# A change to a kernel

A Trainium2 kernel in Tile for eight cores. Each change is traced through the code before it is run; then its result is given, and at the end why.

## The inputs

From the reference program:

~~~python
D_MODEL = 1024
BATCH = 1
SEQ = 512
DEPTH = 1
CHUNK = 64
MEM_LEN = 256
HEAD_DIM = 64
SB_HEADS = 8
SB_WIDTH = SB_HEADS * HEAD_DIM
POOL_WINDOWS = (2, 4, 8, 16)
POOL_GROUPS = 4
POOL_GROUP_DIM = 64
POOL_WIDTH = POOL_GROUPS * POOL_GROUP_DIM
X_HEADS = 4
X_WIDTH = X_HEADS * HEAD_DIM
N_BRANCH = 3
IN_COLS = 3 * SB_WIDTH + POOL_WIDTH + X_WIDTH + N_BRANCH * D_MODEL
Q_BLOCK = 128
N_GROUPS = 4
EXPERTS_PER_GROUP = 4
N_EXPERTS = N_GROUPS * EXPERTS_PER_GROUP
TOP_K = 2
EXPERT_FF = 512
EPS = 1e-6
kernel_name = "stickbreak_pool_memxattn_hiermoe_trunk"
_drawn_inputs = setup_float32
def setup_float32(seed: int = 0) -> dict:
    key = jax.random.key(0)
    ks = jax.random.split(key, 24)
    f = jnp.float32
    L, D = DEPTH, D_MODEL
    def nrm(k, shape, fan_in):
        return jax.random.normal(k, shape, f) * (fan_in ** -0.5)
    def gain(k, shape):
        return 1.0 + 0.02 * jax.random.normal(k, shape, f)
    return {
        "x": jax.random.normal(ks[0], (BATCH, SEQ, D), f),
        "mem": jax.random.normal(ks[1], (BATCH, MEM_LEN, D), f),
        "norm_mix": gain(ks[2], (L, D)),
        "norm_mem": gain(ks[3], (L, D)),
        "w_in": nrm(ks[4], (L, D, IN_COLS), D),
        "w_pool": nrm(ks[5], (L, POOL_GROUPS, POOL_GROUP_DIM, POOL_GROUP_DIM), POOL_GROUP_DIM),
        "pool_scale": gain(ks[6], (L, POOL_WIDTH)),
        "w_kv_mem": nrm(ks[7], (L, D, 2 * X_WIDTH), D),
        "w_up_sb": nrm(ks[8], (L, SB_WIDTH, D), SB_WIDTH),
        "w_up_pool": nrm(ks[9], (L, POOL_WIDTH, D), POOL_WIDTH),
        "w_up_x": nrm(ks[10], (L, X_WIDTH, D), X_WIDTH),
        "w_out": nrm(ks[11], (L, D, D), D),
        "norm_ffn": gain(ks[12], (L, D)),
        "w_group": nrm(ks[13], (L, D, N_GROUPS), D),
        "b_group": 0.01 * jax.random.normal(ks[14], (L, N_GROUPS), f),
        "w_router": nrm(ks[15], (L, D, N_EXPERTS), D),
        "b_router": 0.01 * jax.random.normal(ks[16], (L, N_EXPERTS), f),
        "w_gate": nrm(ks[17], (L, N_EXPERTS, D, EXPERT_FF), D),
        "w_up": nrm(ks[18], (L, N_EXPERTS, D, EXPERT_FF), D),
        "w_down": nrm(ks[19], (L, N_EXPERTS, EXPERT_FF, D), EXPERT_FF),
        "norm_final": gain(ks[20], (D,)),
    }
def setup_float32(seed=0):
    import zlib
    import numpy as np
    out = dict(_drawn_inputs(seed))
    spreads = {}
    factors = {'norm_mix': 2.848,
     'norm_mem': 8.0,
     'pool_scale': 11.289,
     'b_group': 35.248,
     'b_router': 52.688,
     'norm_final': 8.689,
     'norm_ffn': 8.0}
    for name, (base, spread) in spreads.items():
        noise = np.random.default_rng([zlib.crc32(name.encode()), seed]).standard_normal(out[name].shape)
        drawn = base * np.exp(spread * noise) if base else spread * noise
        out[name] = __import__('jax').numpy.asarray(drawn.astype(out[name].dtype))
    for name, factor in factors.items():
        out[name] = (out[name] * factor).astype(out[name].dtype)
    return out
def setup_inputs():
    return {k: jnp.asarray(v).astype(jnp.bfloat16) for k, v in setup_float32(0).items()}
~~~

## The kernel

This version passes the check below. Parts that the changes do not touch are left out, as marked.

~~~python
import numpy as np
import ml_dtypes
import concourse.bass as bass
from concourse import mybir
from concourse.libnrt import PhysicalAddress, get_dma_mask_from_physical, logical_to_physical_core_id
F16 = mybir.dt.float16
BF = mybir.dt.bfloat16
F32 = mybir.dt.float32
I32 = mybir.dt.int32
AF = mybir.ActivationFunctionType
OP = mybir.AluOpType
AX = mybir.AxisListType
ET = mybir.EngineType
EPS = 1e-6
D = 1024
CAP = 112
def input_shard_spec():
    e = (None, ("core_a", "core_b", "hbm"), None, None)
    return {"w_gate": e, "w_up": e, "w_down": e}
def _consts(nc):
    i = np.arange(128)
    eye = np.eye(128, dtype=np.float32)
# ... lines 23 to 25 left out
    before = ((i[:, None] < j[None, :]) & (i[:, None] < 64)).astype(np.float32)
    iota1 = np.broadcast_to(i[None, :] + 1, (128, 128)).astype(np.float32)
# ... lines 28 to 44 left out
def peer(arm, src, dst):
    a, b = (logical_to_physical_core_id(arm.logical - arm.logical % 8 + r, arm.node_id_4) for r in (src, dst))
    to = PhysicalAddress.from_phys(b, node_id=arm.node_id_4)
    return to, get_dma_mask_from_physical(a, b)
def kernel(tc, ins, outs):
# ... lines 50 to 52 left out
    pe, act, dve, pool, sp = nc.tensor, nc.scalar, nc.vector, nc.gpsimd, nc.sync
    d_bf, d_16, d_32, d_band = _consts(nc)
    with tc.sbuf_pool(name="sb", bufs=1) as sb, tc.sbuf_pool(name="wk", bufs=3) as wk, \
            tc.psum_pool(name="ps", bufs=8) as pp:
        def T(shape, dt, name, **kw):
            return sb.tile(shape, dt, name=name, **kw)
        def W(shape, dt, name, **kw):
            return wk.tile(shape, dt, name=name, tag=kw.pop("tag", name), **kw)
        def P(name, shape=(128, 512), dt=F32):
            return pp.tile(list(shape), dt, name=name, tag="bank")
        LNEXP = "natural_log_exp_and_others"
# ... lines 64 to 66 left out
        par_pe, par_dve = pe.partition_id() % 2, dve.partition_id() % 2
# ... lines 68 to 77 left out
        ident, before, onesb, iota1 = (cbf[:, k * 128:(k + 1) * 128] for k in range(4))
        ntri, nones, strict, ident16, negm = (c16[:, k * 128:(k + 1) * 128] for k in range(5))
        identf, halves = c32[:, 0:128], c32[:, 128:256]
        wqk = T([128, 8, 2, 64], BF, "wqk")
# ... lines 82 to 86 left out
        sp.dma_start(out=wvu[:, :, 0:64], in_=w_in[:, bass.ds(pid * 64 + 1024, 64)].rearrange(kp, p=128))
        sp.dma_start(out=wvu[:, :, 64:96], in_=w_in[:, bass.ds(pid * 32 + 1536, 32)].rearrange(kp, p=128))
# ... lines 89 to 95 left out
        sp.dma_start(out=wkx[:], in_=w_kv[:, bass.ds(half * 64, 64)].rearrange(kp, p=128))
        sp.dma_start(out=wqx[:], in_=w_in[:, bass.ds(half * 64 + 1792, 64)].rearrange(kp, p=128))
        sp.dma_start(out=wvx[:], in_=w_kv[:, bass.ds(half * 64 + 256, 64)].rearrange(kp, p=128))
        for s in range(2):
            sp.dma_start(out=wg[:, 4 * s:4 * s + 4, :],
                         in_=w_in[512 * s:512 * s + 512, bass.ds(pid * 384 + 2048, 384)].rearrange(kp, p=128))
        sp.dma_start(out=c16[:], in_=d_16[:, :])
        band = T([128, 304], F16, "band")
        sp.dma_start(out=band[:], in_=d_band[bass.ds(pid, 1), :, :].rearrange("o p f -> (o p) f"))
        wpl = T([128, 2, D], BF, "wpl")
        sp.dma_start(out=wpl[:], in_=ins["w_up_pool"][0].rearrange(kp, p=128))
        wpool = T([32, 8, 64], BF, "wpool")
        sp.dma_start(out=wpool[:], in_=ins["w_pool"][0].rearrange("g (s p) o -> p (g s) o", p=32))
        wsb = T([128, 4, D], BF, "wsb")
        wxm = T([128, 2, D], BF, "wxm")
        w_sb = ins["w_up_sb"][0].rearrange(kp, p=128)
        sp.dma_start(out=wsb[:, 0:2, :], in_=w_sb[:, 0:2, :])
        sp.dma_start(out=rows[32:40, :], in_=ins["norm_ffn"][0].rearrange("(k p) -> k p", p=128))
        sp.dma_start(out=wsb[:, 2:4, :], in_=w_sb[:, 2:4, :])
        sp.dma_start(out=rows[40:42, :], in_=ins["pool_scale"][0].rearrange("(k p) -> k p", p=128))
        sp.dma_start(out=wxm[:], in_=ins["w_up_x"][0].rearrange(kp, p=128))
        wo = T([128, 8, D], BF, "wo")
        wo_v = ins["w_out"][0].rearrange(kp, p=128)
# ... lines 119 to 122 left out
        brow = T([64, 20], BF, "brow")
        eg = T([128, 2, 8, 512], BF, "eg")
        eu = T([128, 2, 8, 512], BF, "eu")
        ed = T([128, 2, 4, D], BF, "ed")
        def half_row(tile, src, h):
            return tile[64 * h:64 * h + 64, :], src[512 * h:512 * h + 512].partition_broadcast(64)
        small = [(c32[:], d_32[:, :]), (cbf[:, 128:512], d_bf[:, 128:512])]
        small += [(xres[64 * h:64 * h + 64, :], x[bass.ds(pid * 64, 64), 512 * h:512 * h + 512]) for h in range(2)]
        small += [(wr[:, :, 4:20], ins["w_router"][0].rearrange(kp, p=128)), (wr[:, :, 0:4], ins["w_group"][0].rearrange(kp, p=128))]
        small += [half_row(g2b, ins["norm_ffn"][0], h) for h in range(2)]
        small += [(brow[:, 0:4], ins["b_group"][0].partition_broadcast(64)), (brow[:, 4:20], ins["b_router"][0].partition_broadcast(64))]
        small += [half_row(g3b, ins["norm_final"], h) for h in range(2)]
        def load_wo(n, after=None):
            held(sp.dma_start(out=wo[:, 2 * n:2 * n + 2, :], in_=wo_v[:, 2 * n:2 * n + 2, :]), after)
        def load_up(e, t, w, after=None, parts=range(2)):
            for s in parts:
                ks = slice(4 * s, 4 * s + 4)
                held(sp.dma_start(out=t[:, e, ks], in_=ins[w][0, e].rearrange(kp, p=128)[:, ks]), after)
        def load_down(e, after=None):
            for s in range(2):
                ks = slice(2 * s, 2 * s + 2)
                held(sp.dma_start(out=ed[:, e, ks], in_=ins["w_down"][0, e].rearrange(kp, p=128)[:, ks]), after)
        def held(dma, after):
            if after is not None:
                tc.add_manual_dep(dma.ins, after.ins.name,
                                  mybir.DependencyInfo(mybir.DependencyClass.Sync, mybir.DependencyReason.DATA),
                                  reason="leave the DMA rings to the exchange")
        for n in range(3):
            load_wo(n)
            for o, i in small[2 * n:2 * n + 2] if n < 2 else ():
                sp.dma_start(out=o, in_=i)
        epsc = T([128, 1], F32, "epsc")
        onesf = T([128, 128], F32, "onesf")
        osb = T([64, 8, 64], F16, "osb")
        oxa = T([64, 8, 64], F16, "oxa")
        zz = T([128, 512], BF, "zz")
        ident2 = T([128, 128], BF, "ident2")
        dve.memset(epsc[:], EPS)
        dve.memset(zz[:], 0.0)
        dve.memset(onesf[:], 1.0)
        pool.memset(oxa[:], 0.0)
        def warm(n, m=128):
            wp = P("wp", (128, 512))
            for _ in range(n):
                pe.matmul(wp[0:m, :], lhsT=zz[:, 0:m], rhs=zz[:], start=True, stop=True)
        gc = T([128, 32], F32, "gc")
        gcq = T([128, 8, 2], F32, "gcq")
        def column_gains(row, n, lo):
            gps = P("gps", (128, 32), BF)
            pe.transpose(gps[:, 0:n], rows[row:row + n, :], ident[row:row + n, row:row + n])
            dve.tensor_copy(gc[:, lo:lo + n], gps[:, 0:n])
        def gains(lo, sh):
            return gc[:, lo:lo + 8].unsqueeze(2).to_broadcast([128, 8, sh])
        d_all = T([32, 8, 2, 64], F16, "d_all")
        o_sb = T([128, 8, 64], F16, "o_sb")
        o_xa = T([128, 8, 64], F16, "o_xa")
        g_all = T([128, 8, 3, 64], F32, "g_all")
        h_all = T([128, 8, 512], BF, "h_all")
        q_all = T([64, 8, 2], F32, "q_all")
        mb = T([128, 8, 2], BF, "mb")
        r_all = [T([128, 8, n], BF, f"r_all{u}") for u, n in enumerate((256, 128, 128))]
        f_all = h_all
        shared = [d_all, o_sb, o_xa, g_all, h_all, q_all, mb] + r_all
        with tc.collective(replica_groups=[list(range(8))], shared_outs=[s[:] for s in shared], sems=15) as cc, \
                tc.manual_schedule(engines={ET.PE, ET.Activation, ET.DVE, ET.Pool, ET.SP}):
            sems = list(cc.sems)
            def exchange(dst, src, acquire, n=1, **kw):
                s = sems.pop(0)
                inc = 0
                if n == 1:
                    dst, src = [dst], [src]
                for a, b in zip(dst, src):
                    inc += cc.remote_dma_broadcast_einops(a, b, remote_sem=s, **kw)
                cc.wait_inc(s, inc, acquire=[acquire])
            class Norm:
                def __init__(self, tiles, nm):
                    n = len(tiles)
                    self.tiles, self.n, self.nm = tiles, n, nm
                    self.T = T([128, 8, n * 128], BF, f"T_{nm}")
                    self.ssq = T([128, n], F32, f"ssq_{nm}")
                    self.rst = T([128, n], F32, f"rst_{nm}")
                    self.rr = T([128, n * 128], F32, f"rr_{nm}")
                def transpose(self, t):
                    tp = P("tp", (128, 8, 128), BF)
                    for k in range(8):
                        pe.transpose(tp[:, k, :], self.tiles[t][:, k * 128:(k + 1) * 128], ident)
                    dve.tensor_copy(self.T[:, :, t * 128:(t + 1) * 128], tp[:])
                def square(self, t):
                    junk = W([128, D], BF, "junk", tag="f")
                    act.activation(junk[:], self.tiles[t][:], AF.Square, accum_out=self.ssq[:, t:t + 1])
                def rstd(self):
                    act.activation(self.rst[:], self.ssq[:], AF.Ln, scale=1.0 / D, bias=epsc[:])
                    act.activation(self.rst[:], self.rst[:], AF.Exp, scale=-0.5)
                def spread(self):
                    n = self.n
                    rp = P(f"rp_{self.nm}", (128, n * 128))
                    dg = W([128, n, 128], F32, "dg", tag="f")
                    dve.tensor_tensor(dg[:], ident.unsqueeze(1).to_broadcast([128, n, 128]),
                                      self.rst[:].unsqueeze(2).to_broadcast([128, n, 128]), OP.mult)
                    pe.matmul(rp[:], lhsT=onesf[:], rhs=dg[:].rearrange("p n c -> p (n c)"), start=True, stop=True)
                    self.rp = rp
            X, M = Norm(xs, "x"), Norm(ms, "m")
# ... lines 225 to 245 left out
            def project_qk(ks):
                for k in ks:
                    pe.matmul(qkp[:], lhsT=wqk16[:, k, :, :].rearrange("p s c -> p (s c)"), rhs=xT[:, k, :],
                              start=(k == 0), stop=(k == 7), skip_group_check=True)
# ... lines 250 to 257 left out
            def split(w, g, nm):
                w32 = T([128, 8, 64], F32, "w32" + nm, tag="x1" if g else "pT")
                w2 = T([128, 8, 128], F16, nm)
                pool.tensor_tensor(w32[:], w[:], gains(g, 64), OP.mult)
                pool.tensor_copy(w2[:, :, 0:64], w32[:])
                pool.tensor_tensor(w2[:, :, 64:128], w32[:], w2[:, :, 0:64], OP.subtract)
                return w2
# ... lines 265 to 274 left out
            def project_vu(ts):
                for t in ts:
                    for k in range(8):
                        pe.matmul(vup[:, t, :], lhsT=xT[:, k, t * 128:(t + 1) * 128], rhs=wvu16[:, k, :],
                                  start=(k == 0), stop=(k == 7))
# ... lines 280 to 290 left out
            def scale_gates(ks):
                for k in ks:
                    dve.tensor_scalar(wg16[:, k, :], wg[:, k, :], gc[:, k:k + 1], None, OP.mult)
            def gate_logits(s, gp=None, ks=range(8)):
                gp = P("gp") if gp is None else gp
                for k in ks:
                    pe.matmul(gp[:], lhsT=wg16[:, k, 128 * s:128 * s + 128], rhs=xT[:, k, :], start=(k == 0), stop=(k == 7),
                              skip_group_check=True)
                return gp
            def gate_scale(s, gp):
                dve.tensor_tensor(gt[:, s].rearrange("p s t -> p (s t)"), gp[:], rr[:], OP.mult)
            def gate_tanh(s):
                gs_ = gt[:, s].rearrange("p s t -> p (s t)")
                act.activation(gs_, gs_, AF.Tanh, scale=0.5)
# ... lines 305 to 408 left out
            dp = P("dp")
            first = True
            for src in (uh, ul):
                for t in range(4):
                    n = min(144, 512 - 128 * t)
                    b = band[:, 144:144 + n] if t == 0 else band[:, 0:n]
                    pe.matmul(dp[0:32, t * 128:t * 128 + n], lhsT=src[:, t, :], rhs=b, start=first, stop=False,
                              skip_group_check=True)
                    first = False
            pe.matmul(dp[0:32, 0:16], lhsT=uh[:, 0, :], rhs=band[:, 288:304], start=False, stop=True, skip_group_check=True)
            column_gains(32, 10, 16)
            d2 = T([32, 8, 2, 64], F16, "d2")
            dpv = dp[0:32, :].rearrange("p (s t) -> p s t", t=64)
            act.copy(d2[:, :, 0, :], dpv)
            dve.tensor_tensor(d2[:, :, 1, :], dpv, d2[:, :, 0, :], OP.subtract)
            exchange(d_all[:], d2[:], d_all[:], rearrange="R p S l t -> S p R l t")
            avp = P("avp")
            for jb in range(4):
                pe.matmul(avp[0:64, jb * 128:], lhsT=v16[:, jb, :], rhs=aa[jb][:], start=(jb == 0), stop=(jb == 3))
            act.copy(osb[:], avp[0:64, :].rearrange("p (s t) -> p s t", t=64))
            exchange(o_sb[0:64], osb[:], o_sb[0:64], rearrange="R p S t -> S p R t")
            gp2 = P("gp")
            gate_logits(2, gp2, range(0, 6))
            ptp = P("ptp", (128, 2, 256), F16)
            for t in range(2):
                for m in range(2):
                    pe.transpose(ptp[:, m, t * 128:(t + 1) * 128], p16s[t][:, m * 128:(m + 1) * 128], ident16)
            pT = T([128, 2, 256], F16, "pT")
            act.copy(pT[:, 0, :], ptp[:, 0, :])
            dve.tensor_copy(pT[:, 1, :], ptp[:, 1, :])
            gate_logits(2, gp2, range(6, 8))
# ... lines 440 to 442 left out
            for m in range(2):
                pe.matmul(xap[:], lhsT=vx[:, m, :], rhs=pT[:, m, :], start=(m == 0), stop=(m == 1))
            mem_out = dve.tensor_copy(oxa[:, bass.ds(par_dve * 4, 4), :], xap[:].rearrange("p (s t) -> p s t", t=64))
            exchange(o_xa[0:64], oxa[:], o_xa[0:64], rearrange="R p S t -> S p R t")
            exchange(g_all[:, :, 2], gt[:, 2], g_all[:, :, 2], rearrange="R p S t -> S p R t")
            plp = P("plp", (128, 2, 64))
            for g in range(4):
                o = plp[64 * (g % 2):64 * (g % 2) + 64, g // 2, :]
                n = 0
                for s in range(2):
                    for l in range(2):
                        pe.matmul(o, lhsT=wpool[:, 2 * g + s, :], rhs=d_all[:, 2 * g + s, l, :], start=(n == 0), stop=(n == 3))
                        n += 1
            load_wo(3, mem_out)
            for o, i in small[4:10]:
                sp.dma_start(out=o, in_=i)
            load_up(0, eg, "w_gate")
            load_up(0, eu, "w_up")
            load_up(1, eg, "w_gate", parts=(0,))
            act.copy(o_sb[64:128, 0:8:2, :], o_sb[0:64, 1:8:2, :])
            act.preload_act_table_set(LNEXP)
            gwr = T([128, 8, 20], F32, "gwr")
            pool.tensor_tensor(gwr[:], wr[:], gains(16, 20), OP.mult)
            pl32 = T([128, 2, 64], F32, "pl32")
            plh = T([128, 2, 64], F16, "plh")
            pll = T([128, 2, 64], F16, "pll")
            for k in range(2):
                dve.tensor_scalar(pl32[:, k, :], plp[:, k, :], gc[:, 24 + k:25 + k], None, OP.mult)
            dve.tensor_copy(plh[:], pl32[:])
            dve.tensor_tensor(pll[:], pl32[:], plh[:], OP.subtract)
            gv = g_all[:].rearrange("p r i t -> p (r i) t")
            mh = T([128, 8, 64], F16, "mh", tag="qT")
            t0 = T([128, 8, 64], F32, "t0", tag="xs0")
            t1 = T([128, 8, 64], F32, "t1", tag="xs1")
            t2_ = T([128, 8, 64], F32, "t2_", tag="xs2")
            def up(w, n, src, nm):
                outs_ = []
                for mm in range(2):
                    o = P(nm, (128, 4, 64))
                    for m in range(4):
                        for r in range(n):
                            pe.matmul(o[:, m, :], lhsT=w[:, r % w.shape[1], (4 * mm + m) * 128:(4 * mm + m + 1) * 128], rhs=src(r),
                                      start=(r == 0), stop=(r == n - 1))
                    outs_.append(o)
                return outs_
            def gated(t, b, ups, mm):
                dve.scalar_tensor_tensor(t[:, 4 * mm:4 * mm + 4], gv[:, 8 * b + 4 * mm:8 * b + 4 * mm + 4], 1.0, ups[mm][:], OP.add, OP.mult)
            usb = up(wsb, 4, lambda r: o_sb[:, 2 * r, :], "usb")
            for mm in range(2):
                gated(t0, 0, usb, mm)
            dve.tensor_tensor(o_xa[0:64, 0:8:4, :], o_xa[0:64, 0:8:4, :], o_xa[0:64, 1:8:4, :], OP.add)
            dve.tensor_tensor(o_xa[64:128, 0:8:4, :], o_xa[0:64, 2:8:4, :], o_xa[0:64, 3:8:4, :], OP.add)
            ux = up(wxm, 2, lambda r: o_xa[:, 4 * r, :], "ux")
            for mm in range(2):
                gated(t2_, 2, ux, mm)
            dve.tensor_tensor(t0[:], t0[:], t2_[:], OP.add)
            upl = up(wpl, 4, lambda r: (plh if r < 2 else pll)[:, r % 2, :], "upl")
            x1p = P("x1p")
            pe.matmul(x1p[:], lhsT=ident2[:], rhs=xres[:], start=True, stop=False, skip_group_check=True)
            for mm in range(2):
                msl = slice(4 * mm, 4 * mm + 4)
                gated(t1, 1, upl, mm)
                dve.tensor_tensor(mh[:, msl], t0[:, msl], t1[:, msl], OP.add)
            for k in range(8):
                for h in range(2):
                    pe.matmul(x1p[64 * h:64 * h + 64, :], lhsT=mh[:, k, :], rhs=wo[:, k, 512 * h:512 * h + 512],
                              start=False, stop=(k == 7), skip_group_check=True)
            x1 = T([128, 512], F32, "x1")
            x1T = T([128, 4, 2, 64], F32, "x1T", tag="xs3")
            h2 = T([128, 512], BF, "h2", tag="qx1")
            cols = (slice(0, 256), slice(256, 512))
            def square_sum(src, sq, c):
                junk = W([128, 512], F32, "junkf", tag="f")
                act.activation(junk[:, 0:src.shape[-1]], src, AF.Square, accum_out=sq[:, c:c + 1])
            def rstd_of(sq, nm):
                n = sq.shape[-1]
                sqp = P(f"sqp_{nm}", (128, 1))
                for c in range(n):
                    pe.matmul(sqp[:], lhsT=halves, rhs=sq[:, c:c + 1], start=(c == 0), stop=(c == n - 1))
                r = T([128, 1], F32, f"r_{nm}")
                act.activation(r[:], sqp[:], AF.Ln, scale=1.0 / D, bias=epsc[:])
                act.activation(r[:], r[:], AF.Exp, scale=-0.5)
                return r
            sq1 = T([128, 2], F32, "sq1")
            xtps = []
            for c, cs in enumerate(cols):
                dve.tensor_scalar(x1[:, cs], x1p[:, cs], 0.5, None, OP.mult)
                square_sum(x1[:, cs], sq1, c)
                xtp = P("xtp", (128, 256))
                for j in range(2):
                    pe.transpose(xtp[:, j * 128:(j + 1) * 128], x1[:, 256 * c + j * 128:256 * c + (j + 1) * 128], identf)
                xtps.append(xtp)
            for c in range(2):
                dve.tensor_copy(x1T[:, 2 * c:2 * c + 2].rearrange("p j h t -> p (j h t)"), xtps[c][:])
            r1 = rstd_of(sq1, "1")
            for c, cs in enumerate(cols):
                dve.scalar_tensor_tensor(h2[:, cs], x1[:, cs], r1[:], g2b[:, cs], OP.mult, OP.mult)
            exchange(h_all[:, :, cols[0]], h2[:, cols[0]], h_all[:, :, cols[0]], repeat="R p f -> S p R f")
            lgp = P("lgp", (64, 20))
            for j in range(4):
                for h in range(2):
                    pe.matmul(lgp[:], lhsT=x1T[:, j, h, :], rhs=gwr[:, 4 * h + j, :], start=(j + h == 0), stop=(j + h == 4))
            lg = T([64, 20], F32, "lg")
            dve.scalar_tensor_tensor(lg[:], lgp[:], r1[0:64, :], brow[:], OP.mult, OP.add)
            gmx = T([64, 1], F32, "gmx")
            ngm = T([64, 1], F32, "ngm")
            dve.tensor_reduce(gmx[:], lg[:, 0:4], AX.X, OP.max)
            ng = T([64, 4], F32, "ng")
            dve.tensor_scalar(ng[:], lg[:, 0:4], gmx[:], -1e30, OP.is_lt, OP.mult)
            elm = T([64, 4, 4], F32, "elm")
            dve.tensor_tensor(elm[:], lg[:, 4:20].rearrange("p (g e) -> p g e", g=4), ng[:].unsqueeze(2).to_broadcast([64, 4, 4]), OP.add)
            elf = elm[:].rearrange("p g e -> p (g e)")
            dve.tensor_scalar(ngm[:], gmx[:], -1.0, None, OP.mult)
            gex = T([64, 4], F32, "gex")
            gsm = T([64, 1], F32, "gsm")
            act.activation(gex[:], lg[:, 0:4], AF.Exp, bias=ngm[:], accum_out=gsm[:])
            top = T([64, 8], F32, "top")
            dve.max(top[:], elf)
            pick = T([64, 8, 2], BF, "pick")
            dve.tensor_scalar(pick[:].rearrange("p s e -> p (s e)"), elf, top[:, 1:2], None, OP.is_ge)
            exchange([mb[0:64], mb[64:128]], [pick[:], pick[:]], mb[:], n=2, rearrange="R p S e -> S p R e")
            exchange(h_all[:, :, cols[1]], h2[:, cols[1]], h_all[:, :, cols[1]], repeat="R p f -> S p R f")
            nv1 = T([64, 1], F32, "nv1")
            dve.tensor_scalar(nv1[:], top[:, 0:1], -1.0, None, OP.mult)
            dve.reciprocal(gsm[:], gsm[:])
            pr = T([64, 16], F32, "pr")
            act.activation(pr[:], elf, AF.Exp, bias=nv1[:])
            pm = T([64, 16], F32, "pm")
            psm = T([64, 1], F32, "psm")
            dve.scalar_tensor_tensor(pm[:], elf, top[:, 1:2], pr[:], OP.is_ge, OP.mult, accum_out=psm[:])
            gate = T([64, 8, 2], F32, "gate")
            dve.reciprocal(psm[:], psm[:])
            dve.tensor_scalar(gate[:].rearrange("p s e -> p (s e)"), pm[:], psm[:], gsm[:], OP.mult, OP.mult)
            warm(10)
            exchange(q_all[:], gate[:], q_all[:], rearrange="R p S e -> S p R e")
            rkp = P("rkp", (128, 8, 2))
            pe.matmul(rkp[:].rearrange("p r e -> p (r e)"), lhsT=before[0:64, :], rhs=mb[0:64].rearrange("p r e -> p (r e)"),
                      start=True, stop=False, skip_group_check=True)
            for r in range(7):
                pe.matmul(rkp[:, r + 1:8, :], lhsT=onesb[0:64, :], rhs=mb[0:64, r:r + 1, :].to_broadcast([64, 7 - r, 2]),
                          start=False, stop=(r == 6), skip_group_check=True)
            cntp = P("cntp", (128, 2))
            for r in range(8):
                pe.matmul(cntp[:], lhsT=onesb[0:64, :], rhs=mb[0:64, r, :], start=(r == 0), stop=(r == 7))
            rk = T([128, 8, 2], F32, "rk")
            slots = dve.scalar_tensor_tensor(rk[:], rkp[:], 1.0, mb[:], OP.add, OP.mult)
            load_up(1, eg, "w_gate", slots, parts=(1,))
            load_up(1, eu, "w_up")
            load_down(0)
            load_down(1)
            for o, i in small[10:]:
                sp.dma_start(out=o, in_=i)
            def one_hot(S, rk):
                for r in range(8):
                    for e in range(2):
                        dve.tensor_scalar(S[:, r, e, :], iota1[:, 0:CAP], rk[:, r, e:e + 1], None, OP.is_equal)
            S = T([128, 8, 2, CAP], BF, "S", tag="wg16")
            one_hot(S, rk)
            q16 = T([64, 8, 2], F16, "q16")
            dve.tensor_copy(q16[:], q_all[:])
            most = T([128, 1], I32, "most")
            dve.tensor_reduce(most[:], cntp[:], AX.X, OP.max)
            def gather(S):
                xt = T([128, 8, 2 * CAP], BF, "xt", tag="T_m")
                xp = [[P(f"xp{jp}{h}", (128, 2, 2 * CAP)) for h in range(2)] for jp in range(2)]
                for jp in range(2):
                    for r in range(8):
                        for j in range(2):
                            for h in range(2):
                                sl = slice(64 * h, 64 * h + 64)
                                pe.matmul(xp[jp][h][:, j, :], lhsT=h_all[sl, r, (2 * jp + j) * 128:(2 * jp + j + 1) * 128],
                                          rhs=S[sl, r].rearrange("p e c -> p (e c)"), start=(r == 0 and j == 0), stop=(r == 7),
                                          skip_group_check=True)
                    act.copy(xt[:, 2 * jp:2 * jp + 2, :], xp[jp][0][:])
                    dve.tensor_copy(xt[:, 4 + 2 * jp:6 + 2 * jp, :], xp[jp][1][:])
                return xt
            def slot_gates(S, tag):
                stp = P("stp", (CAP, 2, 8, 64), BF)
                gsp = P("gsp", (CAP, 2))
                for e in range(2):
                    for r in range(8):
                        pe.transpose(stp[:, e, r, :], S[0:64, r, e, :], ident[0:64, 0:64])
                        pe.matmul(gsp[:, e:e + 1], lhsT=S[0:64, r, e, :], rhs=q16[:, r, e:e + 1], start=(r == 0), stop=(r == 7))
                gs = T([CAP, 2], F32, "gs" + tag)
                dve.tensor_copy(gs[:], gsp[:])
                ST = T([CAP, 2, 8, 64], BF, "ST" + tag, tag=tag)
                return stp, gs, ST
            def expert_up(e, xt):
                ap_, up_ = P("ap_", (128, 4, CAP)), P("up_", (128, 4, CAP))
                for w, o in ((eg, ap_), (eu, up_)):
                    for f in range(4):
                        for k in (0, 1, 4, 5, 2, 3, 6, 7):
                            pe.matmul(o[:, f, :], lhsT=w[:, e, k, f * 128:(f + 1) * 128], rhs=xt[:, k, e * CAP:(e + 1) * CAP],
                                      start=(k == 0), stop=(k == 7))
                sg = W([128, 4, CAP], F32, "sg", tag="f")
                aT = T([128, 4, CAP], BF, f"aT{e}", tag=("kn", "kt")[e])
                act.activation(sg[:], ap_[:], AF.Silu)
                dve.tensor_tensor(aT[:], sg[:], up_[:], OP.mult)
                return aT
            def expert_down(e, aT, gs, tag):
                y = T([CAP, D], BF, f"y{tag}", tag=tag)
                for h in range(2):
                    yep = P("yep", (CAP, 512))
                    for f in range(4):
                        pe.matmul(yep[:], lhsT=aT[:, f, :], rhs=ed[:, e, f, 512 * h:512 * h + 512], start=(f == 0), stop=(f == 3))
                    if h:
                        act.activation(y[:, 512 * h:512 * h + 512], yep[:], AF.Copy, scale=gs[:, e:e + 1])
                    else:
                        dve.tensor_scalar(y[:, 512 * h:512 * h + 512], yep[:], gs[:, e:e + 1], None, OP.mult)
                return y
            xt = gather(S)
            act.preload_act_table_set("silu_and_others")
            stp, gs, ST = slot_gates(S, "wqk")
            ats = [expert_up(0, xt)]
            act.copy(ST[:, 0], stp[:, 0])
            many = nc.values_load(most[0:1, 0:1], engines=[ET.PE, ET.Activation, ET.DVE], min_val=0, max_val=512)
            tc.mark_branch_hint_location("more", many > CAP, engines=[ET.PE, ET.Activation, ET.DVE])
            ats.append(expert_up(1, xt))
            dve.tensor_copy(ST[:, 1], stp[:, 1])
            act.preload_act_table_set(LNEXP)
            ys = [expert_down(e, ats[e], gs, f"m{e}") for e in range(2)]
            def scatter(op_, ST, ys, q, r, c0, n):
                for e in range(2):
                    for h in range(2):
                        pe.matmul(op_[64 * h:64 * h + 64, q, :], lhsT=ST[:, e, r, :],
                                  rhs=ys[e][:, 512 * h + c0:512 * h + c0 + n], start=(e == 0), stop=(e == 1))
            extra = T([128, 8, 512], F32, "extra", tag="wo")
            def overflow(p):
                rk2 = T([128, 8, 2], F32, "rk2")
                dve.tensor_scalar(rk2[:], rk[:], float(CAP * p), None, OP.subtract)
                S2 = T([128, 8, 2, CAP], BF, "S2", tag="wg16")
                one_hot(S2, rk2)
                xt2 = gather(S2)
                stp2, gs2, ST2 = slot_gates(S2, "wqx2")
                act.copy(ST2[:, 0], stp2[:, 0])
                dve.tensor_copy(ST2[:, 1], stp2[:, 1])
                at2 = [expert_up(e, xt2) for e in range(2)]
                ys2 = [expert_down(e, at2[e], gs2, ("wkx2", "wqk16")[e]) for e in range(2)]
                for r in range(8):
                    op_ = P("op_", (128, 1, 512))
                    scatter(op_, ST2, ys2, 0, r, 0, 512)
                    if p == 1:
                        dve.tensor_copy(extra[:, r, :], op_[:, 0, :])
                    else:
                        dve.tensor_tensor(extra[:, r, :], extra[:, r, :], op_[:, 0, :], OP.add)
            with tc.If(many > CAP, preferred_fallthrough_block=True, label="more"):
                overflow(1)
                for p in range(2, -(-512 // CAP)):
                    with tc.If(many > CAP * p, preferred_fallthrough_block=False):
                        overflow(p)
                act.preload_act_table_set(LNEXP)
            snd_all = T([128, 8, 512], BF, "snd", tag="T_x")
            pieces = ((0, 256), (256, 128), (384, 128))
            many_v = nc.values_load(most[0:1, 0:1], engines=[ET.DVE], min_val=0, max_val=512)
            for u, (c0, n) in enumerate(pieces):
                per = 512 // n
                snd = snd_all[:].rearrange("p r f -> p (r f)")[:, 8 * c0:8 * (c0 + n)].rearrange("p (r f) -> p r f", f=n)
                for g in range(8 // per):
                    op_ = P("op_", (128, per, n))
                    for q in range(per):
                        scatter(op_, ST, ys, q, per * g + q, c0, n)
                    if g % 2:
                        act.copy(snd[:, per * g:per * g + per, :], op_[:])
                    else:
                        dve.tensor_copy(snd[:, per * g:per * g + per, :], op_[:])
                with tc.If(many_v > CAP, preferred_fallthrough_block=False):
                    dve.tensor_tensor(snd, snd, extra[:, :, c0:c0 + n], OP.add)
                exchange(r_all[u][:], snd, r_all[u][:], rearrange="R p S f -> S p R f")
            sq2 = T([128, 3], F32, "sq2")
            z = T([128, 512], F32, "z", tag="xs0")
            mps = [P("mp", (128, n)) for _, n in pieces]
            for u, (c0, n) in enumerate(pieces):
                pe.matmul(mps[u][:], lhsT=identf, rhs=x1[:, c0:c0 + n], start=True, stop=False, skip_group_check=True)
            for u, (c0, n) in enumerate(pieces):
                for r in range(8):
                    pe.matmul(mps[u][:], lhsT=ident, rhs=r_all[u][:, r, :], start=False, stop=(r == 7), skip_group_check=True)
                square_sum(mps[u][:], sq2, u)
                dve.tensor_tensor(z[:, c0:c0 + n], mps[u][:], g3b[:, c0:c0 + n], OP.mult)
            r2_ = rstd_of(sq2, "2")
            fo = T([128, 512], BF, "fo", tag="qx2")
            act.activation(fo[:, 320:512], z[:, 320:512], AF.Copy, scale=r2_[:])
            dve.tensor_scalar(fo[:, 0:320], z[:, 0:320], r2_[:], None, OP.mult)
            near, far0, far1 = sems.pop(0), sems.pop(0), sems.pop(0)
            lower, upper = slice(0, 64), slice(64, 128)
            for arm in tc.SwitchCoreId([ET.Pool], n=128):
                rank = arm.logical % 8
                if rank:
                    to, mask = peer(arm, rank, 0)
                    for sem, rows_ in ([(near, slice(0, 128))] if rank < 4 else [(far0, lower), (far1, upper)]):
                        cc.remote_dma(f_all[rows_, rank, :], fo[rows_, :], remote_sem=sem, pid=to.pnc, routing_id=to.rid,
                                      dma_engine_mask=mask)
                else:
                    for sem, rows_, ranks in ((near, slice(0, 128), (1, 2, 3)), (far0, lower, (4, 5, 6, 7)),
                                              (far1, upper, (4, 5, 6, 7))):
                        inc = sum(peer(arm, r, 0)[1].bit_count() for r in ranks)
                        cc.wait_inc(sem, inc, acquire=[f_all[rows_, ranks[0]:ranks[-1] + 1, :]])
            out_v = out.rearrange("(r t) f -> t r f", t=64)
            halves_ = ((lower, slice(0, 512)), (upper, slice(512, 1024)))
            for rows_, cs in halves_:
                sp.dma_start(out=out[0:64, cs], in_=fo[rows_, :])
            for r0, r1 in ((1, 4), (4, 8)):
                for rows_, cs in halves_:
                    sp.dma_start(out=out_v[:, r0:r1, cs], in_=f_all[rows_, r0:r1, :])
~~~

## The check

Each version is built for the chip and then run in the instruction-level simulator with its race detector on. The run must end, and the outputs must be finite and agree with the reference within bounds. A version can fail by a data race, a semaphore race, a deadlock, NaN or inf, wrong values, a read of memory that it has not written, or a refusal by the build. The simulator fills memory that was never written with NaN and refuses most reads of bytes that still belong to an earlier tile. Tile gives a tile its slot at its first write; tiles of one tag take their slots in the order in which the code first writes them, while other ready work may be reordered; a deadlock over slots is found when the kernel is built.

## Change 1, to the kernel above

~~~diff
--- before.py
+++ after.py
@@ -148,18 +148,20 @@
                                   mybir.DependencyInfo(mybir.DependencyClass.Sync, mybir.DependencyReason.DATA),
                                   reason="leave the DMA rings to the exchange")
         for n in range(3):
+            for o, i in small[(0, 0, 4)[n]:(0, 4, 10)[n]]:
+                sp.dma_start(out=o, in_=i)
             load_wo(n)
-            for o, i in small[2 * n:2 * n + 2] if n < 2 else ():
-                sp.dma_start(out=o, in_=i)
         epsc = T([128, 1], F32, "epsc")
         onesf = T([128, 128], F32, "onesf")
         osb = T([64, 8, 64], F16, "osb")
         oxa = T([64, 8, 64], F16, "oxa")
         zz = T([128, 512], BF, "zz")
+        mark = T([128, 2], BF, "mark")
         ident2 = T([128, 128], BF, "ident2")
         dve.memset(epsc[:], EPS)
         dve.memset(zz[:], 0.0)
         dve.memset(onesf[:], 1.0)
+        dve.memset(mark[:, bass.ds(par_dve, 1)], 0.0)
         pool.memset(oxa[:], 0.0)
         def warm(n, m=128):
             wp = P("wp", (128, 512))
@@ -454,11 +456,8 @@
                         pe.matmul(o, lhsT=wpool[:, 2 * g + s, :], rhs=d_all[:, 2 * g + s, l, :], start=(n == 0), stop=(n == 3))
                         n += 1
             load_wo(3, mem_out)
-            for o, i in small[4:10]:
-                sp.dma_start(out=o, in_=i)
             load_up(0, eg, "w_gate")
             load_up(0, eu, "w_up")
-            load_up(1, eg, "w_gate", parts=(0,))
             act.copy(o_sb[64:128, 0:8:2, :], o_sb[0:64, 1:8:2, :])
             act.preload_act_table_set(LNEXP)
             gwr = T([128, 8, 20], F32, "gwr")
@@ -488,21 +487,22 @@
             def gated(t, b, ups, mm):
                 dve.scalar_tensor_tensor(t[:, 4 * mm:4 * mm + 4], gv[:, 8 * b + 4 * mm:8 * b + 4 * mm + 4], 1.0, ups[mm][:], OP.add, OP.mult)
             usb = up(wsb, 4, lambda r: o_sb[:, 2 * r, :], "usb")
-            for mm in range(2):
-                gated(t0, 0, usb, mm)
+            gated(t0, 0, usb, 0)
             dve.tensor_tensor(o_xa[0:64, 0:8:4, :], o_xa[0:64, 0:8:4, :], o_xa[0:64, 1:8:4, :], OP.add)
             dve.tensor_tensor(o_xa[64:128, 0:8:4, :], o_xa[0:64, 2:8:4, :], o_xa[0:64, 3:8:4, :], OP.add)
-            ux = up(wxm, 2, lambda r: o_xa[:, 4 * r, :], "ux")
-            for mm in range(2):
-                gated(t2_, 2, ux, mm)
-            dve.tensor_tensor(t0[:], t0[:], t2_[:], OP.add)
+            gated(t0, 0, usb, 1)
             upl = up(wpl, 4, lambda r: (plh if r < 2 else pll)[:, r % 2, :], "upl")
             x1p = P("x1p")
             pe.matmul(x1p[:], lhsT=ident2[:], rhs=xres[:], start=True, stop=False, skip_group_check=True)
+            ux = up(wxm, 2, lambda r: o_xa[:, 4 * r, :], "ux")
             for mm in range(2):
                 msl = slice(4 * mm, 4 * mm + 4)
                 gated(t1, 1, upl, mm)
-                dve.tensor_tensor(mh[:, msl], t0[:, msl], t1[:, msl], OP.add)
+                pool.tensor_tensor(t0[:, msl], t0[:, msl], t1[:, msl], OP.add)
+            for mm in range(2):
+                msl = slice(4 * mm, 4 * mm + 4)
+                gated(t2_, 2, ux, mm)
+                dve.tensor_tensor(mh[:, msl], t0[:, msl], t2_[:, msl], OP.add)
             for k in range(8):
                 for h in range(2):
                     pe.matmul(x1p[64 * h:64 * h + 64, :], lhsT=mh[:, k, :], rhs=wo[:, k, 512 * h:512 * h + 512],
@@ -535,8 +535,9 @@
             for c in range(2):
                 dve.tensor_copy(x1T[:, 2 * c:2 * c + 2].rearrange("p j h t -> p (j h t)"), xtps[c][:])
             r1 = rstd_of(sq1, "1")
-            for c, cs in enumerate(cols):
+            def normed(cs):
                 dve.scalar_tensor_tensor(h2[:, cs], x1[:, cs], r1[:], g2b[:, cs], OP.mult, OP.mult)
+            normed(cols[0])
             exchange(h_all[:, :, cols[0]], h2[:, cols[0]], h_all[:, :, cols[0]], repeat="R p f -> S p R f")
             lgp = P("lgp", (64, 20))
             for j in range(4):
@@ -561,6 +562,7 @@
             pick = T([64, 8, 2], BF, "pick")
             dve.tensor_scalar(pick[:].rearrange("p s e -> p (s e)"), elf, top[:, 1:2], None, OP.is_ge)
             exchange([mb[0:64], mb[64:128]], [pick[:], pick[:]], mb[:], n=2, rearrange="R p S e -> S p R e")
+            normed(cols[1])
             exchange(h_all[:, :, cols[1]], h2[:, cols[1]], h_all[:, :, cols[1]], repeat="R p f -> S p R f")
             nv1 = T([64, 1], F32, "nv1")
             dve.tensor_scalar(nv1[:], top[:, 0:1], -1.0, None, OP.mult)
@@ -586,20 +588,24 @@
                 pe.matmul(cntp[:], lhsT=onesb[0:64, :], rhs=mb[0:64, r, :], start=(r == 0), stop=(r == 7))
             rk = T([128, 8, 2], F32, "rk")
             slots = dve.scalar_tensor_tensor(rk[:], rkp[:], 1.0, mb[:], OP.add, OP.mult)
-            load_up(1, eg, "w_gate", slots, parts=(1,))
+            load_up(1, eg, "w_gate", slots)
             load_up(1, eu, "w_up")
             load_down(0)
             load_down(1)
             for o, i in small[10:]:
                 sp.dma_start(out=o, in_=i)
-            def one_hot(S, rk):
+            def one_hot(S, Sg, rk):
                 for r in range(8):
                     for e in range(2):
-                        dve.tensor_scalar(S[:, r, e, :], iota1[:, 0:CAP], rk[:, r, e:e + 1], None, OP.is_equal)
+                        eng = pool if r > 5 else dve
+                        eng.tensor_scalar(S[:, r, e, :], iota1[:, 0:CAP], rk[:, r, e:e + 1], None, OP.is_equal)
+                for e in range(2):
+                    for r in range(8):
+                        pool.tensor_scalar(Sg[:, r, e, :], iota1[0:64, 0:CAP], rk[0:64, r, e:e + 1], q_all[:, r, e:e + 1],
+                                           OP.is_equal, OP.mult)
             S = T([128, 8, 2, CAP], BF, "S", tag="wg16")
-            one_hot(S, rk)
-            q16 = T([64, 8, 2], F16, "q16")
-            dve.tensor_copy(q16[:], q_all[:])
+            Sg = T([64, 8, 2, CAP], F16, "Sg", tag="T_x")
+            one_hot(S, Sg, rk)
             most = T([128, 1], I32, "most")
             dve.tensor_reduce(most[:], cntp[:], AX.X, OP.max)
             def gather(S):
@@ -616,51 +622,52 @@
                     act.copy(xt[:, 2 * jp:2 * jp + 2, :], xp[jp][0][:])
                     dve.tensor_copy(xt[:, 4 + 2 * jp:6 + 2 * jp, :], xp[jp][1][:])
                 return xt
-            def slot_gates(S, tag):
-                stp = P("stp", (CAP, 2, 8, 64), BF)
-                gsp = P("gsp", (CAP, 2))
+            def to_slots(Sg, tag):
+                stp = P("stp", (CAP, 2, 8, 64), F16)
                 for e in range(2):
                     for r in range(8):
-                        pe.transpose(stp[:, e, r, :], S[0:64, r, e, :], ident[0:64, 0:64])
-                        pe.matmul(gsp[:, e:e + 1], lhsT=S[0:64, r, e, :], rhs=q16[:, r, e:e + 1], start=(r == 0), stop=(r == 7))
-                gs = T([CAP, 2], F32, "gs" + tag)
-                dve.tensor_copy(gs[:], gsp[:])
-                ST = T([CAP, 2, 8, 64], BF, "ST" + tag, tag=tag)
-                return stp, gs, ST
+                        pe.transpose(stp[:, e, r, :], Sg[:, r, e, :], ident16[0:64, 0:64])
+                ST = T([CAP, 2, 8, 64], F16, "ST" + tag, tag=tag)
+                act.copy(ST[:, 0], stp[:, 0])
+                dve.tensor_copy(ST[:, 1], stp[:, 1])
+                return ST
             def expert_up(e, xt):
                 ap_, up_ = P("ap_", (128, 4, CAP)), P("up_", (128, 4, CAP))
-                for w, o in ((eg, ap_), (eu, up_)):
-                    for f in range(4):
-                        for k in (0, 1, 4, 5, 2, 3, 6, 7):
-                            pe.matmul(o[:, f, :], lhsT=w[:, e, k, f * 128:(f + 1) * 128], rhs=xt[:, k, e * CAP:(e + 1) * CAP],
-                                      start=(k == 0), stop=(k == 7))
+                for part in ((0, 1, 4, 5), (2, 3, 6, 7)):
+                    for w, o in ((eg, ap_), (eu, up_)):
+                        for f in range(4):
+                            for k in part:
+                                pe.matmul(o[:, f, :], lhsT=w[:, e, k, f * 128:(f + 1) * 128], rhs=xt[:, k, e * CAP:(e + 1) * CAP],
+                                          start=(k == 0 and f == 0), stop=(k == 7), skip_group_check=True)
                 sg = W([128, 4, CAP], F32, "sg", tag="f")
                 aT = T([128, 4, CAP], BF, f"aT{e}", tag=("kn", "kt")[e])
                 act.activation(sg[:], ap_[:], AF.Silu)
                 dve.tensor_tensor(aT[:], sg[:], up_[:], OP.mult)
                 return aT
-            def expert_down(e, aT, gs, tag):
+            def expert_down(e, aT, tag):
                 y = T([CAP, D], BF, f"y{tag}", tag=tag)
                 for h in range(2):
                     yep = P("yep", (CAP, 512))
                     for f in range(4):
                         pe.matmul(yep[:], lhsT=aT[:, f, :], rhs=ed[:, e, f, 512 * h:512 * h + 512], start=(f == 0), stop=(f == 3))
                     if h:
-                        act.activation(y[:, 512 * h:512 * h + 512], yep[:], AF.Copy, scale=gs[:, e:e + 1])
+                        act.copy(y[:, 512 * h:512 * h + 512], yep[:])
                     else:
-                        dve.tensor_scalar(y[:, 512 * h:512 * h + 512], yep[:], gs[:, e:e + 1], None, OP.mult)
+                        dve.tensor_copy(y[:, 512 * h:512 * h + 512], yep[:])
                 return y
             xt = gather(S)
             act.preload_act_table_set("silu_and_others")
-            stp, gs, ST = slot_gates(S, "wqk")
             ats = [expert_up(0, xt)]
-            act.copy(ST[:, 0], stp[:, 0])
-            many = nc.values_load(most[0:1, 0:1], engines=[ET.PE, ET.Activation, ET.DVE], min_val=0, max_val=512)
-            tc.mark_branch_hint_location("more", many > CAP, engines=[ET.PE, ET.Activation, ET.DVE])
+            many = nc.values_load(most[0:1, 0:1], engines=[ET.PE, ET.Activation, ET.DVE, ET.Pool], min_val=0, max_val=512)
+            tc.mark_branch_hint_location("more", many > CAP, engines=[ET.PE, ET.Activation, ET.DVE, ET.Pool])
+            ST = to_slots(Sg, "wqk")
             ats.append(expert_up(1, xt))
-            dve.tensor_copy(ST[:, 1], stp[:, 1])
             act.preload_act_table_set(LNEXP)
-            ys = [expert_down(e, ats[e], gs, f"m{e}") for e in range(2)]
+            ys = [expert_down(e, ats[e], f"m{e}") for e in range(2)]
+            pieces = ((0, 256), (256, 128), (384, 128))
+            mps = [P("mp", (128, n)) for _, n in pieces]
+            for u, (c0, n) in enumerate(pieces):
+                pe.matmul(mps[u][:], lhsT=identf, rhs=x1[:, c0:c0 + n], start=True, stop=False, skip_group_check=True)
             def scatter(op_, ST, ys, q, r, c0, n):
                 for e in range(2):
                     for h in range(2):
@@ -671,13 +678,12 @@
                 rk2 = T([128, 8, 2], F32, "rk2")
                 dve.tensor_scalar(rk2[:], rk[:], float(CAP * p), None, OP.subtract)
                 S2 = T([128, 8, 2, CAP], BF, "S2", tag="wg16")
-                one_hot(S2, rk2)
+                Sg2 = T([64, 8, 2, CAP], F16, "Sg2", tag="T_x")
+                one_hot(S2, Sg2, rk2)
                 xt2 = gather(S2)
-                stp2, gs2, ST2 = slot_gates(S2, "wqx2")
-                act.copy(ST2[:, 0], stp2[:, 0])
-                dve.tensor_copy(ST2[:, 1], stp2[:, 1])
+                ST2 = to_slots(Sg2, "wqx2")
                 at2 = [expert_up(e, xt2) for e in range(2)]
-                ys2 = [expert_down(e, at2[e], gs2, ("wkx2", "wqk16")[e]) for e in range(2)]
+                ys2 = [expert_down(e, at2[e], ("wkx2", "wqk16")[e]) for e in range(2)]
                 for r in range(8):
                     op_ = P("op_", (128, 1, 512))
                     scatter(op_, ST2, ys2, 0, r, 0, 512)
@@ -692,7 +698,6 @@
                         overflow(p)
                 act.preload_act_table_set(LNEXP)
             snd_all = T([128, 8, 512], BF, "snd", tag="T_x")
-            pieces = ((0, 256), (256, 128), (384, 128))
             many_v = nc.values_load(most[0:1, 0:1], engines=[ET.DVE], min_val=0, max_val=512)
             for u, (c0, n) in enumerate(pieces):
                 per = 512 // n
@@ -710,9 +715,6 @@
                 exchange(r_all[u][:], snd, r_all[u][:], rearrange="R p S f -> S p R f")
             sq2 = T([128, 3], F32, "sq2")
             z = T([128, 512], F32, "z", tag="xs0")
-            mps = [P("mp", (128, n)) for _, n in pieces]
-            for u, (c0, n) in enumerate(pieces):
-                pe.matmul(mps[u][:], lhsT=identf, rhs=x1[:, c0:c0 + n], start=True, stop=False, skip_group_check=True)
             for u, (c0, n) in enumerate(pieces):
                 for r in range(8):
                     pe.matmul(mps[u][:], lhsT=ident, rhs=r_all[u][:, r, :], start=False, stop=(r == 7), skip_group_check=True)
~~~

### Trace

1. The diff, in order.
 - Loads: `small[4:10]` is issued before the collective, and all of `eg[:, 1]` is loaded at `slots`.
 - New tile `mark` [128,2] BF, with one DVE memset at `bass.ds(par_dve, 1)`.
 - `load_up(1, eg, "w_gate", parts=(0,))` is removed.
 - Merge: `ux` moves behind `upl` and `x1p`, and a Pool add forms `t0 + t1`.
 - `h2[:, cols[1]]` is made later, by `normed`.
 - `one_hot` splits S between DVE and Pool and builds the gated `Sg` (F16, tag "T_x").
 - `slot_gates` becomes `to_slots`, with F16 `stp` and `ST`; `gs` and `q16` go.
 - `expert_up` interleaves two banks with one start each, and `expert_down` copies without a scale.
 - `many` is loaded on Pool too; `mps` (three banks) opens before the overflow block.

2. Loads. `small` has 2+2+2+2+2+2 = 12 entries. The loop issues `small[0:0]`, `small[0:4]` and `small[4:10]`, and `small[10:]` stays after `slots`, so each entry is issued once. `load_up(1, eg, "w_gate", slots)` uses `parts=range(2)`: ks 0..3, then 4..7. All eight k planes of `eg[:, 1]` are therefore written, and they are first read in `expert_up(1, xt)`. The allocations of `wr` and `g2b` are left out, so their tags cannot be inspected; the printed `brow` has a slot of its own.

3. `mark`. Column 0 or 1 is memset and nothing reads the tile. `par_dve` is set in `par_pe, par_dve = ...`, above the memset. The offset is at most 1 of 2 columns, so it stays in bounds. It costs a few bytes, while `q16` and the `gs` tiles disappear.

4. Merge. Does a half of `t0`, `t1` or `t2_` get read before it is written? DVE order is `gated(t0,0,usb,0)`, the two `o_xa` adds, `gated(t0,0,usb,1)`, `gated(t1,...)` for mm 0 and 1, then for each mm `gated(t2_)` and the `mh` add. Pool's `t0[:, msl]` add needs both inputs of that half, and both are earlier DVE writes. `mh[:, msl]` then waits for Pool on the same half. Pool never waits for a DVE instruction that itself follows a wait on that Pool add. The sum is t0+t1+t2 in F32 with one F16 rounding into `mh`, as before, with only the F32 order changed. All Pool operands are SBUF; `ups` and `upl` in PSUM stay on DVE, as the Trainium skill's PSUM page demands by giving GpSimd no PSUM port.

5. Banks in the merge. From `plp` on, PE first writes `usb` (2), `upl` (2), `x1p` (1) and `ux` (2): with `plp`, eight tiles at most. `usb` is freed by `gated(t0,...)`, which needs nothing from `ux`. The `ux` matmuls need the `o_xa` adds, which DVE issues before any `upl` read. No cycle over slots appears.

6. `normed`. The first exchange reads `h2[:, 0:256]` only. The later DVE write covers 256..511, and `normed(cols[1])` stands directly before the exchange that sends those columns. `r1`, `x1` and `g2b` are still live there. The order of `sems.pop(0)` does not change.

7. `one_hot`. S[:, r, e, :] is written by DVE for r = 0..5 and by Pool for r = 6, 7, so the regions are disjoint and all 16 are covered. Sg loops over e = 0,1 and r = 0..7: 16 writes of [64,112]. The Pool operands are `iota1[0:64, 0:CAP]` in BF, whose integers up to 112 are exact, and two [64,1] F32 scalars, `rk` and `q_all`. The value is (iota1 == rk) * gate; an unpicked token has rk = 0 and iota1 starts at 1, so it gives 0. Could Pool read `q_all` before it arrives? `exchange(q_all[:], ...)` stands earlier and its `wait_inc` acquires `q_all[:]`. `rk` comes from DVE, not from a preceding Pool write, so the skill's warning about consecutive Pool instructions on different cores does not bite.

8. Tag "T_x". Is X's transposed tile still needed when Sg takes its slot? The last printed read of `xT` is `gate_logits(2, gp2, range(6, 8))`, long before. Sg takes 8*2*112*2 = 3584 bytes against X's 8*512*2 = 8192. Code order of first writes is X.T, Sg, Sg2 in each overflow, then `snd`. Sg's last read is in `to_slots(Sg, "wqk")`, before the If. Each Sg2 is read by its own `to_slots` before the next. `snd` comes after all of them.

9. `to_slots`. `stp` is (112,2,8,64) F16, 2*8*64*2 = 2048 bytes, exactly one bank. Input, identity `ident16[0:64, 0:64]` and output are all F16. The skill says a 2-byte transpose writes whole words in pairs; each 64-element run is even and aligned, so elements land in place. ACT copies `stp[:, 0]` and DVE `stp[:, 1]`, both after PE. They share a bank across engines, so a collision question arises; Tile serializes two engines within a PSUM tile. The contents of `_consts` are partly left out, but `ident16` already serves in the `ptp` transposes. ST at 2048 bytes fits tag "wqk", which is 8*2*64*2 = 2048.

10. Gate placement. Before, y was scaled by `gs` and ST was 0/1; now y is plain and ST carries the gate. The product in `scatter` is the same sum. Gates were F16 in `q16` and are F16 now. `lhsT=ST` F16 against BF `ys` is a mixed pair like `lhsT=mh` F16 against BF `wo`. Overflow uses `Sg2` made from `rk2`, so its gates follow the shifted slots.

11. `expert_up`. `ap_` takes 4*112*4 = 1792 bytes, one bank. First trip: f=0, k=0 has start, clearing the bank's bits and writing columns 0..111. At f=1, k=0 there is no start; the bits of columns 112..223 are clear, so the write overwrites. k=1,4,5 add. The second part adds k=2,3,6,7 for each f; the last is f=3, k=7. `up_` has its own start in another bank. Does any start fall after partial sums exist? Only k==0 and f==0 starts, once per tile, so no sum is lost.

12. `mps` opened early. Each tile has its own bank, so starts in other banks leave its bits alone. Three of eight banks stay held, leaving five. Overflow's `gather` takes 4 and `stp` the fifth. `ap_`/`up_` for both experts need 4, reusing `xp` slots freed by the copies in `gather`. `yep` reuses slots freed by Silu, the product and `stp` copies, all earlier on ACT and DVE. Piece 0 takes four `op_` tiles, each drained by a copy. `rstd_of(sq2, "2")` takes one. If slots rotated strictly, the held banks would block; the tile allocator works from free slots, so they do not.

13. Pool in the If. Overflow now has Pool instructions, and `many` is loaded with `ET.Pool`, so the outer and nested Ifs have a Pool register. `many_v` guards a DVE add only. `most` is written by DVE before the load. On Pool, the `q_all` send precedes the Sg work in code, and the `r_all` sends follow the If, so no core withholds a send another needs for its Sg.

14. Weighing. No certain fault appears. The riskiest new access is the early hold of three `mps` banks across the overflow block, closed by the five remaining banks covering `gather` plus `stp`. Next is Pool's read of `q_all`, closed by the acquire in its exchange. Unseen tags of `g2b` and `wr`, and Pool's handling of `tensor_scalar` with two pointer scalars, leave some doubt. The forecast is a pass.

Verdict before the run: it passes the check (chance of passing: 80 in 100).

### Result

The version deadlocked.

~~~text
concourse.bass_interp.DeadlockException: Deadlock detected!
Tile xp00_1254 (needed by I-1216, BassTileConditionalBlock from kernel.py::694) is waiting for a slot of tag 'bank' of pool 'ps' (bufs=8); only 3 of that tag's slots are held (by mp_1209, mp_1210, mp_1211), but this control-flow block can't start until as many are free as its body uses.
If the tiles on a line above must be live at the same time, raise bufs= for their tag or give some of them another tag.
Core 0, ins I-2595, InstTensorLoad from kernel.py::701 deadlocked waiting for instruction I-1216, BassTileConditionalBlock from kernel.py::694 to start in instruction I-2595
Core 0, ins I-2598, InstRegisterAlu from kernel.py::701 deadlocked waiting for instruction I-2595, InstTensorLoad from kernel.py::701 to start in instruction I-2598
Core 0, ins I-2600, InstRegisterAlu from kernel.py::701 deadlocked waiting for instruction I-2595, InstTensorLoad from kernel.py::701 to start in instruction I-2600
Core 0, ins I-2605, InstMatmult from kernel.py::674 deadlocked waiting for instruction I-1216, BassTileConditionalBlock from kernel.py::694 to start in instruction I-2605
Core 0, ins I-2605, InstMatmult from kernel.py::67
~~~

## Trying a fix

The message names the outer `with tc.If(many > CAP, ...)` (line 694). It cannot start: `mp_1209` to `mp_1211` hold three of eight `bank` slots, and the block needs as many free as its body uses, `xp00_1254` among them. Step 12 counted five free as enough, by reuse inside the body; the block's demand exceeds five. The `mps` lines, moved above the block, set this off. Their banks are freed only by `square_sum` and the `z` product after the last exchanges, so block and holders wait in a cycle. The `many_v` load (701) and a `scatter` matmul (674) merely queue behind it; the message is cut there. A repair must leave no `mp` live at the block's start. Opening them just behind it keeps the early start before `scatter`. The later DVE Ifs allocate no bank.

~~~diff
--- before.py
+++ after.py
@@ -666,7 +666,4 @@
             ys = [expert_down(e, ats[e], f"m{e}") for e in range(2)]
             pieces = ((0, 256), (256, 128), (384, 128))
-            mps = [P("mp", (128, n)) for _, n in pieces]
-            for u, (c0, n) in enumerate(pieces):
-                pe.matmul(mps[u][:], lhsT=identf, rhs=x1[:, c0:c0 + n], start=True, stop=False, skip_group_check=True)
             def scatter(op_, ST, ys, q, r, c0, n):
                 for e in range(2):
@@ -698,4 +695,7 @@
                         overflow(p)
                 act.preload_act_table_set(LNEXP)
+            mps = [P("mp", (128, n)) for _, n in pieces]
+            for u, (c0, n) in enumerate(pieces):
+                pe.matmul(mps[u][:], lhsT=identf, rhs=x1[:, c0:c0 + n], start=True, stop=False, skip_group_check=True)
             snd_all = T([128, 8, 512], BF, "snd", tag="T_x")
             many_v = nc.values_load(most[0:1, 0:1], engines=[ET.DVE], min_val=0, max_val=512)
~~~

At the block every earlier bank has a reader that frees it, so all eight can be free. Behind it the three `mp` tiles leave five. Each `op_` is drained by one copy, and `sqp_2` needs one more, so these fit. No bank is allocated in the `many_v` blocks. The remaining risk is a fault the deadlock hid, chiefly Pool's `tensor_scalar` with two pointer scalars or the gated F16 transposes. A pass is expected. Chance of passing: 83 in 100.

The patched version passed the check.

The run confirms that opening `mps` behind the outer If cures the fault, for the check alone, as the patched version was not run on a chip. It gives up opening those sums ahead of the block; after the exchanges, as in the first kernel, would also do. "A repair must leave no `mp` live" is unproven, since the block's count is not printed. "every earlier bank has a reader" is false: `wp` in `warm` is never read; its slot is freed after its last matmul.

## Why change 1 failed

A conditional block is scheduled as one unit, and by the message it starts once as many slots of a tag are free as its body uses. Here five slots were free and it did not start, so its body uses at least six, even if straight code could have recycled five. In the first kernel `mps` was allocated after the last `r_all` exchange, so no such tile was open across the outer If.

On a chip. The build stops while the instructions are being ordered, so no program exists and nothing reaches a chip.

The trace in hindsight. Step 12 failed. It named the right lines and counted the right number, "leaving five", then asked only whether five suffice if banks are recycled one by one: "the tile allocator works from free slots, so they do not". That reuse was assumed to hold for a conditional block as it does for straight code. The printed code gave the warning: one `overflow` call requests 4 `xp`, 1 `stp`, 4 `ap_`/`up_`, 4 `yep` and 8 `op_` tiles, 21 requests of tag "bank", and the body holds four such calls. It could therefore use more than five of the eight slots, and by the message it does. The block's exact count is not printed.

Step 13 visited the same If and checked only registers and sends. Step 14 ranked the early hold of `mps` as the riskiest access but closed it by "the five remaining banks covering `gather` plus `stp`", leaving out `ap_`, `up_`, `yep` and `op_`. Step 5's count, 1 + 2 + 2 + 1 + 2 = 8, is right, and that region holds no If.

To carry over. To carry over: when a change lets tiles that a conditional block does not use, in PSUM or SBUF, stay live across that block while its body allocates the same tag, check that the slots left free cover all that the body allocates, since the block must find them free before it starts; check also whether the last uses that free the held tiles stand after the block.
